# A change to a kernel

A Trainium2 kernel in raw Bass. Each change is traced through the code before it is run; then its result is given, and at the end why.

## The inputs

From the reference program:

~~~python
D_MODEL = 1024
BATCH = 1
SEQ = 128
DEPTH = 2
DEC_BATCH = 1
DEC_SEQ = 512
PAST_LEN = 128
GRID_W = 64
BLOCK = 128
WINDOW = 128
ATTN_HEADS = 8
KV_HEADS = 2
GROUP = ATTN_HEADS // KV_HEADS
HEAD_DIM = 64
D_ATTN = ATTN_HEADS * HEAD_DIM
D_ATTN_IN = D_ATTN + 2 * KV_HEADS * HEAD_DIM
RWKV_HEADS = 8
RWKV_HEAD_DIM = 64
D_RWKV = RWKV_HEADS * RWKV_HEAD_DIM
LORA_W = 64
LORA_A = 64
LORA_G = 128
D_RWKV_IN = 3 * D_RWKV + 2 * LORA_W + 2 * LORA_A + LORA_G
D_IN_AB = D_ATTN_IN + D_RWKV_IN
SHIFT_WIDTH = 3
ROPE_BASE = 10000.0
D_CONV = D_MODEL
CONV_WIDTH = 31
PEER_HEADS = 8
N_KEYS = 128
N_EXPERTS = N_KEYS * N_KEYS
D_QUERY = 256
PEER_TOPK = 16
N_EVEN = (DEPTH + 1) // 2
N_ODD = DEPTH // 2
RMS_EPS = 1e-6
LN_EPS = 1e-5
GN_EPS = 64e-5
kernel_name = 'hybrid_diffusion_prefix_trunk_step'
~~~

The reference program's inputs, by name, type and shape:

~~~text
x_prompt: float32 [1, 128, 1024]
x_sample: float32 [1, 512, 1024]
cache_k: float32 [1, 1, 128, 2, 64]
cache_v: float32 [1, 1, 128, 2, 64]
state_rwkv: float32 [1, 1, 2, 8, 64, 64]
c: float32 [1, 1024]
c_ctx: float32 [1024]
mod_w: float32 [2, 1024, 6144]
mod_b: float32 [2, 6144]
norm_g: float32 [2, 2, 1024]
ab_w_in: float32 [1, 1024, 2688]
ab_w_out: float32 [1, 1024, 1024]
ab_sink: float32 [1, 8]
ab_shift_w: float32 [1, 3, 1920]
ab_k_k: float32 [1, 512]
ab_k_a: float32 [1, 512]
ab_r_k: float32 [1, 512]
ab_w0: float32 [1, 2, 512]
ab_w2: float32 [1, 2, 64, 512]
ab_a0: float32 [1, 2, 512]
ab_a2: float32 [1, 2, 64, 512]
ab_g2: float32 [1, 128, 512]
ab_gn_g: float32 [1, 512]
ab_gn_b: float32 [1, 512]
cv_w_pw1: float32 [1, 1024, 2048]
cv_b_pw1: float32 [1, 2048]
cv_w_dw: float32 [1, 31, 1024]
cv_b_dw: float32 [1, 1024]
cv_ln_g: float32 [1, 1024]
cv_ln_b: float32 [1, 1024]
cv_w_pw2: float32 [1, 1024, 1024]
cv_b_pw2: float32 [1, 1024]
peer_w_q: float32 [2, 1024, 2048]
peer_keys: float32 [2, 2, 8, 128, 128]
peer_u: float32 [2, 16384, 1024]
peer_v: float32 [2, 16384, 1024]
final_g: float32 [1024]
~~~

## The kernel

This version passes the check below. Parts that the changes do not touch are left out, as marked.

~~~python
from contextlib import ExitStack
import numpy as np
import concourse.bass as bass
from concourse import mybir
F32 = mybir.dt.float32
U32 = mybir.dt.uint32
ALU = mybir.AluOpType
ACT = mybir.ActivationFunctionType
AXX = mybir.AxisListType.X
P = 128
D = 1024
KD = D // P
T_CTX, T_LAT = 128, 512
T = T_CTX + T_LAT
NT = T // P
DEPTH = 2
HEADS, KV, HD = 8, 2, 64
D_ATTN = HEADS * HD
D_AIN = D_ATTN + 2 * KV * HD
D_RW = 512
NCC = D_RW // P
# ... lines 22 to 27 left out
CH = 64
NEG = -1.0e30
LOW = -3.0e38
SQ = 384
# ... lines 32 to 82 left out
    reset = np.ones((P, T), np.float32)
# ... lines 84 to 100 left out
    def step(ins, wait=True):
        n[0] += 1
        ins.then_inc(sem, 1)
        if wait:
            eng.wait_ge(sem, n[0])
        return n[0]
    return step
def phase_modulation(K):
    nc, io = K.nc, K.io
    NCH = 6 * D // 512
    RING = 4
    with ExitStack() as mem:
        sb = lambda n, s, d=F32: mem.enter_context(nc.sbuf_tensor(n, s, d))
# ... lines 114 to 116 left out
        bias = sb("mod_bias", [2, DEPTH * 6 * D])
        rows = sb("mod_rows", [2, DEPTH, 6, D])
        normg = sb("mod_normg", [2, DEPTH, 2, D])
        ps = mem.enter_context(nc.psum_tensor("mod_ps", [P, 8, 512], F32))
# ... lines 121 to 182 left out
        sb = lambda n, s, d=F32: mem.enter_context(nc.sbuf_tensor(tag + n, s, d))
        rows = sb("rows", [P, 2, 2, D])
# ... lines 185 to 188 left out
        ps = mem.enter_context(nc.psum_tensor(tag + "ps", [P, 8, 512], F32))
        rows_in, squares, mean_done, root_done = K.sem(tag + "rows_in"), K.sem(tag + "squares"), K.sem(tag + "mean"), K.sem(tag + "root")
# ... lines 191 to 237 left out
        sb = lambda n, s, d=F32: mem.enter_context(nc.sbuf_tensor(tag + n, s, d))
# ... lines 239 to 242 left out
        ps = mem.enter_context(nc.psum_tensor(tag + "ps", [P, 4, 1024], F32))
# ... lines 244 to 306 left out
def phase_experts(K, layer, h, scores, yacc):
# ... lines 308 to 310 left out
    R = 8
    G = TOPK
    with ExitStack() as mem:
        sb = lambda n, s, d=F32: mem.enter_context(nc.sbuf_tensor(tag + n, s, d))
# ... lines 315 to 339 left out
        ps = mem.enter_context(nc.psum_tensor(tag + "ps", [P, 4, D], F32))
# ... lines 341 to 345 left out
        carried = K.sem(tag + "carried")
# ... lines 347 to 350 left out
        with nc.Block() as block:
# ... lines 352 to 413 left out
            def _(dve):
                def choosing(i, par):
# ... lines 416 to 429 left out
                    V = nc.vector
# ... lines 431 to 574 left out
def phase_gate_add(K, layer, site, y, tag):
    nc = K.nc
    with ExitStack() as mem:
        rows = mem.enter_context(nc.sbuf_tensor(tag + "rows", [P, 2, D], F32))
# ... lines 579 to 595 left out
        sb = lambda n, s: mem.enter_context(nc.sbuf_tensor(f"peer{layer}_{n}", s, F32))
# ... lines 597 to 607 left out
VEC = {}
_at = 0
for _name, _n in VEC_ROWS:
    VEC[_name] = _at
# ... lines 612 to 614 left out
def phase_vectors(K):
    nc, io = K.nc, K.io
    with ExitStack() as mem:
        rows = mem.enter_context(nc.sbuf_tensor("vec_rows", [P, 3, P], F32))
        ps = mem.enter_context(nc.psum_tensor("vec_ps", [P, 3, P], F32))
# ... lines 620 to 645 left out
def phase_inproj(K, hT, qT, kT, vT, u):
# ... lines 647 to 651 left out
    with ExitStack() as mem:
        wring = mem.enter_context(nc.sbuf_tensor("in_wring", [P, RING, KD, P], F32))
        pad = mem.enter_context(nc.sbuf_tensor("in_pad", [P, RING, PAD], F32))
        ps = mem.enter_context(nc.psum_tensor("in_ps", [P, RING, 1024], F32))
# ... lines 656 to 659 left out
        with nc.Block() as block:
# ... lines 661 to 705 left out
            def _(dve):
                nc.vector.memset(pad[:], 0.0).then_inc(padded, RING)
                with dve.Fori(0, (NB - NA) // RING) as i:
                    for r in range(RING):
                        dve.wait_ge(copied, i * RING + (RING + NA + r + 1))
                        for tap in range(3):
                            for n, (c, width, start) in enumerate(segs):
                                dst = u[:, bass.ds(i * RING + r, 1), c:c + width].rearrange("p a t -> p (a t)")
                                src = pad[:, r, start + tap:start + tap + width]
# ... lines 715 to 717 left out
                                else:
                                    dve.wait_ge(conv_step, i * (RING * 6) + (r * 6 + 2 * (tap - 1) + n + 1))
                                    ins = nc.vector.scalar_tensor_tensor(dst, src, wt, dst, ALU.mult, ALU.add)
# ... lines 721 to 723 left out
def phase_attention(K, qT, kT, vT, mixT):
    nc, io, ident = K.nc, K.io, K.ident
    with ExitStack() as mem:
        sb = lambda n, s, d=F32: mem.enter_context(nc.sbuf_tensor("at_" + n, s, d))
# ... lines 728 to 740 left out
        blocks = [(4, [0]), (4, [None, 1, 2]), (0, [None, 1, 2, 3]), (0, [None, 2, 3, 4]), (0, [None, 3, 4])]
        items = [(t, c, g) for t in range(NT) for c in range(4) for g in range(2)]
        with nc.Block() as block:
# ... lines 744 to 756 left out
            def _(pe):
                for n in range(NT + 1):
                    src = vT[:, n * P:(n + 1) * P] if n < NT else kT[:, 0:P]
# ... lines 760 to 764 left out
                for n in range(5):
                    if n >= 2:
                        pe.wait_ge(rot_step, 3 * (n - 1))
                    src = qT[:, n, T_CTX:T] if n < 4 else kT[:, T_CTX:T]
                    nc.tensor.matmul(ps_s[:, n % 2, :], perm[:], src, start=True, stop=True).then_inc(rot_done, 1)
                def scores(n):
# ... lines 771 to 773 left out
                    rows = slice(g * HD, (g + 1) * HD)
# ... lines 775 to 803 left out
                N = len(items)
# ... lines 805 to 812 left out
            def _(dve):
# ... lines 814 to 826 left out
                for n, (t, c, g) in enumerate(items):
# ... lines 828 to 833 left out
                    nc.vector.tensor_tensor_reduce(out=s[:, p, 0:width], in0=ps_s[:, p, 0:width], in1=mask[:, first * P:first * P + width], scale=1.0,
                                                   scalar=sink[:, g * 4 + c:g * 4 + c + 1], op0=ALU.add, op1=ALU.max,
# ... lines 836 to 839 left out
                    nc.vector.tensor_tensor(st[:, p, 4:5], st[:, p, 2:3], st[:, p, 3:4], ALU.add).then_inc(den_step, 1)
# ... lines 841 to 845 left out
            def _(act):
                act.wait_ge(kv_turned, 1)
                nc.scalar.copy(kvtok[:, 0:4, :].rearrange("p t c -> p (t c)"), ps_t[:, 0, :]).then_inc(kv_copied, 1)
                act.wait_ge(kv_turned, 2)
                nc.scalar.copy(kvtok[:, 4:6, :].rearrange("p t c -> p (t c)"), ps_t[:, 1, 0:2 * P]).then_inc(kv_copied, 1)
                nc.scalar.copy(kcT[:], ps_t[:, 1, 2 * P:3 * P]).then_inc(kv_copied, 1)
                def copy_p(n):
                    width = len(blocks[items[n][0]][1]) * P
# ... lines 854 to 856 left out
                    nc.scalar.copy(pT[:, n % 2, 0:width], ps_t[:, n % 2, 0:width]).then_inc(p_copied, 1)
                def copy_o(t):
                    act.wait_ge(o_done, 8 * (t + 1))
                    nc.scalar.copy(mixT[:, 0:4, t * P:(t + 1) * P], ps_o[:, t % 2, :].rearrange("p (c q) -> p c q", c=4)).then_inc(o_copied, 1)
                N = len(items)
                for n in range(N):
                    t, c, g = items[n]
                    p, width = n % 2, len(blocks[t][1]) * P
                    act.wait_ge(negated, n + 1)
                    nc.scalar.activation(s[:, p, 0:width], s[:, p, 0:width], ACT.Exp, bias=st[:, p, 1:2], accum_out=st[:, p, 2:3]).then_inc(expd, 1)
                    nc.scalar.activation(st[:, p, 3:4], sink[:, g * 4 + c:g * 4 + c + 1], ACT.Exp, bias=st[:, p, 1:2]).then_inc(expd, 1)
                    if n >= 1:
                        copy_p(n - 1)
                    if n >= 10 and n % 8 == 2:
                        copy_o(n // 8 - 1)
                copy_p(N - 1)
                copy_o(NT - 1)
def mm640(nc, ps, b, lhsT, rhs):
    nc.tensor.matmul(ps[:, b, SQ:512], lhsT, rhs[:, 0:T_CTX], start=True, stop=True)
    return nc.tensor.matmul(ps[:, b, 512:1024], lhsT, rhs[:, T_CTX:T], start=True, stop=True)
def phase_scan_prep(K, u, q1, q2, k1, k2, pc, mixT):
    nc, io = K.nc, K.io
    NCK = T // CH
    N = 2 * NCC
    with ExitStack() as mem:
        sb = lambda n, s, d=F32: mem.enter_context(nc.sbuf_tensor("sp_" + n, s, d))
# ... lines 883 to 894 stand in the diff
            def _(sp):
                sp.dma_start(w2[:], io["ab_w2"][0].rearrange("d r c -> (d r) c")).then_inc(S["par_in"], 16)
                sp.dma_start(a2[:], io["ab_a2"][0].rearrange("d r c -> (d r) c")).then_inc(S["par_in"], 16)
                sp.dma_start(g2[:], io["ab_g2"][0]).then_inc(S["par_in"], 16)
                sp.dma_start(hsum[:], K.const["headsum"]).then_inc(S["par_in"], 16)
# ... lines 900 to 1003 stand in the diff
        state_ready, state_turned, state_sent = (K.sem(f"sc{tag}_" + n) for n in ("state_ready", "state_turned", "state_sent"))
        pool_done, pe_done, act_done, dve_done = ([K.sem(f"sc{tag}_{e}{g}") for g in range(G)] for e in ("pool", "pe", "act", "dve"))
        LM = (1 + LEVELS) * 2 * G * CH // 2
        masks_set = K.sem(f"sc{tag}_masks_set")
# ... lines 1008 to 1014 stand in the diff
        after_act = lambda eng, g, i, k: eng.wait_ge(act_done[g], i * ACT_N + (ACT_N + k))
        after_dve = lambda eng, g, i, k: eng.wait_ge(dve_done[g], i * DVE_N + (DVE_N + k))
        after_pool = lambda eng, g, i, k: eng.wait_ge(pool_done[g], i * POOL_N + (POOL_N + k))
        start = lambda g, i: i * CH + first if g == 0 else i * (-CH) + (first + (chunks - 1) * CH)
        number = lambda g, i: i + first // CH if g == 0 else i * -1 + (first // CH + chunks - 1)
        with nc.Block() as block:
            def state_rows(dram, d, e):
                return dram[0, 0, d].rearrange("(c e) v k -> e v c k", e=2)[e]
            @block.sync
            def _(sp):
                sp.dma_start(smask[:].rearrange("p a g c -> p (a g c)"), K.const["scanmask"]).then_inc(const_in, 16)
                for n, buf in enumerate((AA, BD)):
                    sp.dma_start(buf[:].rearrange("p g w c t -> p (g w c t)")[:, 0:LM], K.const["levmask"][:, n * LM:(n + 1) * LM]).then_inc(const_in, 16)
                sp.dma_start(eye[:], K.const["eye64"]).then_inc(const_in, 16)
                if state_in is not None:
                    for d in range(G):
                        for e in range(2):
                            sp.dma_start(Sn[64 * e:64 * e + 64, d], state_rows(state_in, d, e)).then_inc(const_in, 16)
                if state_out is not None:
                    sp.wait_ge(state_sent, 1)
                    for d in range(G):
                        for e in range(2):
                            sp.dma_start(state_rows(state_out, d, e), W[64 * e:64 * e + 64, d]).then_inc(state_done, 16)
                    sp.wait_ge(state_done, 64)
            N_CONST = 64 + (64 if state_in is not None else 0)
            @block.gpsimd
            def _(pool):
# ... lines 1042 to 1057 stand in the diff
            @block.tensor
            def _(pe):
                def heads(g, r, *terms, n_chunk=0):
                    if n_chunk is not None:
                        pe.sem_inc(carried, 1)
                    for c in range(NCC):
                        for e in range(2):
                            rows = slice(64 * e, 64 * e + 64)
                            for n, (l, m) in enumerate(terms):
                                last = nc.tensor.matmul(region(g, r)[rows, c, :], l[rows] if l is eye else l[rows, g, c, :],
# ... lines 1068 to 1073 stand in the diff
                        for c in range(NCC):
                            for e in range(2):
                                rows = slice(64 * e, 64 * e + 64)
                                last = nc.tensor.matmul(region(g, 0)[rows, c, :], Sn[rows, g, c, :], eye[rows], start=True, stop=True)
                    last.then_inc(state_turned, 1)
                for g in range(G):
                    pe.sem_inc(pe_done[g], PE_N)
                pe.wait_ge(state_ready, 1)
                with pe.Fori(0, chunks) as i:
# ... lines 1083 to 1100 stand in the diff
                    for g in range(G):
                        after_act(pe, g, i, ACT_W + 1)
                        heads(g, 6, (XT, W))
                    for g in range(G):
                        after_act(pe, g, i, ACT_W + 2)
                        heads(g, 0, (S, q2c), (V, DT), (U, ET))
                        heads(g, 2, (k2T, V), (k1T, U), n_chunk=None)
                if state_out is not None:
                    for g in range(G):
                        pe.wait_ge(dve_done[g], DVE_N * (chunks + 1))
                        pe.wait_ge(act_done[g], ACT_N * (chunks + 1))
                        for c in range(NCC):
                            for e in range(2):
                                rows = slice(64 * e, 64 * e + 64)
                                last = nc.tensor.matmul(region(g, 0)[rows, c, :], S[rows, g, c, :], eye[rows], start=True, stop=True)
                    last.then_inc(state_turned, 1)
            @block.scalar
            def _(act):
                act.wait_ge(const_in, N_CONST)
                for g in range(G):
                    act.sem_inc(act_done[g], ACT_N)
# ... lines 1122 to 1128 stand in the diff
                            after_pe(act, g, i, 8 + 3 * l + 1)
                            nc.scalar.copy(M[:, g], region(g, 0)).then_inc(act_done[g], 1)
                    for g in range(G):
                        after_pe(act, g, i, PE_W + 1)
                        nc.scalar.copy(W[:, g], region(g, 4)).then_inc(act_done[g], 1)
                    for g in range(G):
                        after_pe(act, g, i, PE_W + 2)
# ... lines 1136 to 1142 stand in the diff
                    nc.scalar.copy(W[:], ps[:, :, 0, 0]).then_inc(state_sent, 1)
            @block.vector
            def _(dve):
                dve.wait_ge(const_in, N_CONST)
# ... lines 1147 to 1153 stand in the diff
                    dve.wait_ge(state_turned, 1)
                    nc.vector.tensor_copy(S[:], ps[:, :, 0, 0]).then_inc(state_ready, 1)
                for g in range(G):
                    dve.sem_inc(dve_done[g], DVE_N)
                dve.wait_ge(state_ready, 1)
                with dve.Fori(0, chunks) as i:
# ... lines 1160 to 1182 stand in the diff
                        after_dve(dve, g, i, DVE_S + 1)
                        nc.vector.tensor_tensor(S[:, g], Sn[:, g], pcc[:, g].unsqueeze(2).to_broadcast([P, NCC, CH]), ALU.mult).then_inc(dve_done[g], 1)
def phase_scan_out(K, u, q2, mixT):
    nc = K.nc
    with ExitStack() as mem:
        sb = lambda n, s, d=F32: mem.enter_context(nc.sbuf_tensor("so_" + n, s, d))
        hmean = sb("hmean", [P, P])
        y, sq, sd = sb("y", [P, NCC, T]), sb("sq", [P, NCC, T]), sb("sd", [P, NCC, T])
        ps = mem.enter_context(nc.psum_tensor("so_ps", [P, 4, 1024], F32))
        S = {n: K.sem("so_" + n) for n in ("hsum_in", "own", "mean_const", "y_done", "mean_done", "centred", "squared", "var_done", "root_done")}
        with nc.Block() as block:
            @block.sync
            def _(sp):
                sp.dma_start(hmean[:], K.const["headsum"]).then_inc(S["hsum_in"], 16)
            @block.tensor
            def _(pe):
                pe.wait_ge(S["mean_const"], 1)
                for cc in range(NCC):
# ... lines 1201 to 1203 left out
                    mm640(nc, ps, cc % 2, hmean[:], y[:, cc, :]).then_inc(S["mean_done"], 1)
                for cc in range(NCC):
                    pe.wait_ge(S["squared"], cc + 1)
                    if cc >= 2:
                        pe.wait_ge(S["root_done"], cc - 1)
                    mm640(nc, ps, 2 + cc % 2, hmean[:], sq[:, cc, :]).then_inc(S["var_done"], 1)
            @block.scalar
            def _(act):
                for cc in range(NCC):
                    act.wait_ge(S["centred"], cc + 1)
                    nc.scalar.activation(sq[:, cc, :], y[:, cc, :], ACT.Square).then_inc(S["squared"], 1)
                for cc in range(NCC):
                    act.wait_ge(S["var_done"], cc + 1)
                    nc.scalar.activation(sd[:, cc, :], ps[:, 2 + cc % 2, SQ:1024], ACT.Sqrt, bias=K.gneps[:, 0:1]).then_inc(S["root_done"], 1)
            @block.vector
            def _(dve):
                step = chain_on(dve, S["own"])
                dve.wait_ge(S["hsum_in"], 16)
                nc.vector.tensor_scalar(hmean[:], hmean[:], 1.0 / HD, None, ALU.mult).then_inc(S["mean_const"], 1)
                for cc in range(NCC):
                    nc.vector.tensor_tensor(y[:, cc, :], q2[:, 0, cc, :], q2[:, 1, cc, :], ALU.add).then_inc(S["y_done"], 1)
                for cc in range(NCC):
                    dve.wait_ge(S["mean_done"], cc + 1)
                    nc.vector.tensor_tensor(y[:, cc, :], y[:, cc, :], ps[:, cc % 2, SQ:1024], ALU.subtract).then_inc(S["centred"], 1)
                for cc in range(NCC):
                    g, b = (K.vec[:, VEC[n] + cc:VEC[n] + cc + 1] for n in ("ab_gn_g", "ab_gn_b"))
                    out = mixT[:, 4 + cc, :]
                    dve.wait_ge(S["root_done"], cc + 1)
                    step(nc.vector.reciprocal(sd[:, cc, :], sd[:, cc, :]))
# ... lines 1233 to 1236 left out
def phase_outproj(K, tag, srcT, load_w, w_total, layer, bias=None):
    nc = K.nc
    with ExitStack() as mem:
        sb = lambda n, s, d=F32: mem.enter_context(nc.sbuf_tensor(tag + n, s, d))
        w = sb("w", [P, KD, D])
        rows = sb("rows", [P, 2, D])
        brow = sb("brow", [P, D])
        y = sb("y", [P, NT, D])
        ps = mem.enter_context(nc.psum_tensor(tag + "ps", [P, 4, D], F32))
        w_in, rows_in, y_done, own = (K.sem(tag + n) for n in ("w_in", "rows_in", "y_done", "own"))
        gated = K.sem(tag + "gated")
        with nc.Block() as block:
# ... lines 1249 to 1267 left out
            def _(dve):
                step = chain_on(dve, own)
# ... lines 1270 to 1288 left out
def phase_mixer_even(K):
    nc = K.nc
    with ExitStack() as mem:
        sb = lambda s, n, shape: s.enter_context(nc.sbuf_tensor("ev_" + n, shape, F32))
        mixT = sb(mem, "mixT", [P, KD, T])
        with ExitStack() as mixing:
# ... lines 1295 to 1304 left out
            q1, q2, k1, k2 = (sb(mixing, n, [P, 2, NCC, T]) for n in ("q1", "q2", "k1", "k2"))
            pc = sb(mixing, "pc", [P, T // CH, 2, NCC])
# ... lines 1307 to 1313 left out
def phase_glu(K, hT, glu):
    nc, io = K.nc, K.io
    RING = 2
    with ExitStack() as mem:
        wring = mem.enter_context(nc.sbuf_tensor("gl_wring", [P, RING, 2, KD, P], F32))
        sg = mem.enter_context(nc.sbuf_tensor("gl_sg", [P, RING, T], F32))
        ps = mem.enter_context(nc.psum_tensor("gl_ps", [P, 2 * RING, 1024], F32))
        w_in = [K.sem(f"gl_w_in{r}") for r in range(RING)]
        block_done, sig_done, glu_done = (K.sem("gl_" + n) for n in ("block_done", "sig_done", "glu_done"))
        w = io["cv_w_pw1"][0].rearrange("(k p) n -> p k n", p=P)
        bias = VEC["cv_b_pw1"]
        with nc.Block() as block:
# ... lines 1326 to 1345 left out
            def _(act):
                with act.Fori(0, KD // RING) as i:
                    for r in range(RING):
                        act.wait_ge(block_done, i * RING + (RING + r + 1))
                        act.wait_ge(glu_done, i * RING + (r + 1))
                        nc.scalar.activation(sg[:, r, :], ps[:, 2 * r + 1, SQ:1024], ACT.Sigmoid,
                                             bias=K.vec[:, bass.ds(i * RING + (bias + KD + r), 1)]).then_inc(sig_done, 1)
            @block.vector
            def _(dve):
                nc.vector.memset(glu[:], 0.0).then_inc(glu_done, RING)
                dve.wait_ge(glu_done, RING)
                with dve.Fori(0, KD // RING) as i:
                    for r in range(RING):
                        dve.wait_ge(sig_done, i * RING + (r + 1))
                        for n, (c, width, start) in enumerate(CSEGS):
                            ins = nc.vector.scalar_tensor_tensor(
# ... lines 1362 to 1364 left out
def phase_depthwise(K, glu, cv):
    nc = K.nc
    NPE, RING = 3, 8
    with ExitStack() as mem:
        diag = mem.enter_context(nc.sbuf_tensor("dw_diag", [P, RING, P], F32))
        ps = mem.enter_context(nc.psum_tensor("dw_ps", [P, NPE, 1024], F32))
        diag_ready, tap_done, block_out, own = (K.sem("dw_" + n) for n in ("diag_ready", "tap_done", "block_out", "own"))
        tap_col = lambda w, c: K.vec[:, VEC_DW + w * KD + c:VEC_DW + w * KD + c + 1]
        with nc.Block() as block:
# ... lines 1374 to 1395 left out
            def _(dve):
                with dve.Fori(0, KD - NPE) as i:
                    for w in range(CONVW):
                        for n, (c, width, start) in enumerate(CSEGS):
                            dst = cv[:, bass.ds(i + NPE, 1), c:c + width].rearrange("p a t -> p (a t)")
                            src = glu[:, bass.ds(i + NPE, 1), start + w:start + w + width].rearrange("p a t -> p (a t)")
# ... lines 1402 to 1404 left out
                            else:
                                dve.wait_ge(own, i * (2 * CONVW) + (2 * (w - 1) + n + 1))
                                ins = nc.vector.scalar_tensor_tensor(dst, src, wt, dst, ALU.mult, ALU.add)
                            ins.then_inc(own, 1)
def phase_conv_norm(K, cv):
    nc = K.nc
    with ExitStack() as mem:
        sb = lambda n, s, d=F32: mem.enter_context(nc.sbuf_tensor("cn_" + n, s, d))
        mean = sb("mean", [P, P])
        sq = sb("sq", [P, KD, T])
        sd = sb("sd", [P, T])
        ps = mem.enter_context(nc.psum_tensor("cn_ps", [P, 2, 1024], F32))
        S = {n: K.sem("cn_" + n) for n in ("mean_const", "mean_done", "centred", "squared", "var_done", "root_done", "inverted", "scaled", "out")}
# ... lines 1418 to 1457 left out
        sb = lambda s, n, shape: s.enter_context(nc.sbuf_tensor("od_" + n, shape, F32))
# ... lines 1459 to 1468 left out
def phase_final(K):
    nc, x = K.nc, K.x
    with ExitStack() as mem:
        sb = lambda n, s: mem.enter_context(nc.sbuf_tensor("fin_" + n, s, F32))
        g, y = sb("g", [P, D]), sb("y", [P, NT, D])
        ss, ms, rt, rstd = (sb(n, [P, NT]) for n in ("ss", "ms", "rt", "rstd"))
        g_in, squares, mean_done, root_done, inverted, y_done, out = (K.sem("fin_" + n) for n in ("g_in", "squares", "mean", "root", "inverted", "y", "out"))
# ... lines 1476 to 1510 left out
        K = Ctx(nc, io)
        K.const, K.outs, K.dump = const, outs, dump
        sb = lambda n, s, d=F32: stack.enter_context(nc.sbuf_tensor(n, s, d))
        K.x = sb("x", [P, NT, D])
        K.ident = sb("ident", [P, P])
        K.vec = sb("vec", [P, P + 2 * TAP_ROWS])
        K.gneps = sb("gneps", [P, 2])
        K.modrows = nc.dram_tensor("modrows", (2, DEPTH * 6 * D), F32, kind="Internal").ap()
# ... lines 1519 to 1553 left out
~~~

## The check

Each version is built for the chip and then run in the instruction-level simulator with its race detector on. The run must end, and the outputs must be finite and agree with the reference within bounds. A version can fail by a data race, a semaphore race, a deadlock, NaN or inf, wrong values, a read of memory that it has not written, or a refusal by the build. The simulator fills memory that was never written with NaN and refuses most reads of bytes that still belong to an earlier tile.

## Change 1, to the kernel above

~~~diff
--- before.py
+++ after.py
@@ -883,12 +883,13 @@
         w2, a2, g2 = sb("w2", [P, D_RW]), sb("a2", [P, D_RW]), sb("g2", [P, D_RW])
         hsum, reset = sb("hsum", [P, P]), sb("reset", [P, T])
         oneka, rkh = sb("oneka", [P, NCC]), sb("rkh", [P, NCC])
-        kh, sq, nrm, a, kt, ktsum = (sb(n, [P, T]) for n in ("kh", "sq", "nrm", "a", "kt", "ktsum"))
-        ld, cs, ce, en = (sb(n, [P, T]) for n in ("ld", "cs", "ce", "en"))
+        nrm, kt, ktsum = (sb(n, [P, T]) for n in ("nrm", "kt", "ktsum"))
+        kh, a, ld, cs, ce, en = (sb(n, [P, 2, T]) for n in ("kh", "a", "ld", "cs", "ce", "en"))
         ps = mem.enter_context(nc.psum_tensor("sp_ps", [P, 4, 1024], F32))
         S = {n: K.sem("sp_" + n) for n in ("par_in", "own", "lora_done", "kk_done", "sq_done", "n2_done", "root_done",
                                            "z_done", "az_done", "sig_done", "a_done", "c_ready", "exps_done", "ops_done",
-                                           "g_done", "g_copied", "bonus_prod", "bonus_sum")}
+                                           "g_done", "g_copied", "bonus_prod", "bonus_sum", "bonus_read", "kh_done")}
+        RATE = float(np.exp(-0.5))
         vcol = lambda name, j: K.vec[:, VEC[name] + j:VEC[name] + j + 1]
         with nc.Block() as block:
             @block.sync
@@ -900,104 +901,158 @@
                 sp.dma_start(reset[:], K.const["reset"]).then_inc(S["par_in"], 16)
             @block.tensor
             def _(pe):
+                def gates(n):
+                    cols, rows = slice(n // 2 * P, (n // 2 + 1) * P), slice(64 * (n % 2), 64 * (n % 2) + 64)
+                    if n:
+                        pe.wait_ge(S["sig_done"], n)
+                        pe.wait_ge(S["a_done"], n)
+                    mm640(nc, ps, 1, w2[rows, cols], u[rows, 12, :]).then_inc(S["z_done"], 1)
+                    mm640(nc, ps, 2, a2[rows, cols], u[rows, 13, :]).then_inc(S["az_done"], 1)
+                def norms(cc):
+                    pe.wait_ge(S["sq_done"], cc + 1)
+                    mm640(nc, ps, 0, hsum[:], nrm).then_inc(S["n2_done"], 1)
+                def bonus(cc):
+                    pe.wait_ge(S["g_copied"], cc + 1)
+                    pe.wait_ge(S["bonus_prod"], cc + 1)
+                    mm640(nc, ps, 3, hsum[:], kt).then_inc(S["bonus_sum"], 1)
                 pe.wait_ge(S["par_in"], 80)
                 pe.wait_ge(S["lora_done"], 2)
-                for cc in range(NCC):
-                    cols = slice(cc * P, (cc + 1) * P)
-                    pe.wait_ge(S["sq_done"], cc + 1)
-                    mm640(nc, ps, 0, hsum[:], sq).then_inc(S["n2_done"], 1)
-                    for d in range(2):
-                        n, rows = 2 * cc + d, slice(64 * d, 64 * d + 64)
-                        if n:
-                            pe.wait_ge(S["sig_done"], n)
-                            pe.wait_ge(S["a_done"], n)
-                        mm640(nc, ps, 1, w2[rows, cols], u[rows, 12, :]).then_inc(S["z_done"], 1)
-                        mm640(nc, ps, 2, a2[rows, cols], u[rows, 13, :]).then_inc(S["az_done"], 1)
-                    if cc:
-                        pe.wait_ge(S["g_copied"], cc)
-                    mm640(nc, ps, 3, g2[:, cols], u[:, 14, :]).then_inc(S["g_done"], 1)
-                    pe.wait_ge(S["bonus_prod"], cc + 1)
-                    mm640(nc, ps, 0, hsum[:], ktsum).then_inc(S["bonus_sum"], 1)
+                norms(0)
+                gates(0)
+                for n in range(N):
+                    cc, d = n // 2, n % 2
+                    if n + 1 < N:
+                        gates(n + 1)
+                    if d == 0:
+                        if cc + 1 < NCC:
+                            norms(cc + 1)
+                        if cc:
+                            bonus(cc - 1)
+                    else:
+                        if cc:
+                            pe.wait_ge(S["bonus_read"], cc)
+                        mm640(nc, ps, 3, g2[:, cc * P:(cc + 1) * P], u[:, 14, :]).then_inc(S["g_done"], 1)
+                bonus(NCC - 1)
             @block.scalar
             def _(act):
+                def root(cc):
+                    act.wait_ge(S["kk_done"], cc + 1)
+                    if cc:
+                        act.wait_ge(S["kh_done"], cc)
+                    nc.scalar.activation(nrm[:], kh[:, cc % 2, :], ACT.Square).then_inc(S["sq_done"], 1)
+                    act.wait_ge(S["n2_done"], cc + 1)
+                    nc.scalar.activation(nrm[:], ps[:, 0, SQ:1024], ACT.Sqrt).then_inc(S["root_done"], 1)
+                def gates(n):
+                    cc, d, p = n // 2, n % 2, n % 2
+                    act.wait_ge(S["z_done"], n + 1)
+                    if n >= 2:
+                        act.wait_ge(S["ops_done"], n - 1)
+                    nc.scalar.activation(ld[:, p, :], ps[:, 1, SQ:1024], ACT.Sigmoid, bias=vcol("ab_w0", 4 * d + cc)).then_inc(S["sig_done"], 1)
+                    act.wait_ge(S["az_done"], n + 1)
+                    nc.scalar.activation(a[:, p, :], ps[:, 2, SQ:1024], ACT.Sigmoid, bias=vcol("ab_a0", 4 * d + cc)).then_inc(S["a_done"], 1)
                 nc.scalar.activation(u[:, 12, :], u[:, 12, :], ACT.Tanh).then_inc(S["lora_done"], 1)
                 nc.scalar.activation(u[:, 14, :], u[:, 14, :], ACT.Sigmoid).then_inc(S["lora_done"], 1)
-                for cc in range(NCC):
-                    act.wait_ge(S["kk_done"], cc + 1)
-                    nc.scalar.activation(sq[:], kh[:], ACT.Square).then_inc(S["sq_done"], 1)
-                    act.wait_ge(S["n2_done"], cc + 1)
-                    nc.scalar.activation(nrm[:], ps[:, 0, SQ:1024], ACT.Sqrt).then_inc(S["root_done"], 1)
-                    for d in range(2):
-                        n = 2 * cc + d
-                        if n:
-                            act.wait_ge(S["ops_done"], n)
-                        act.wait_ge(S["z_done"], n + 1)
-                        nc.scalar.activation(ld[:], ps[:, 1, SQ:1024], ACT.Sigmoid, bias=vcol("ab_w0", 4 * d + cc)).then_inc(S["sig_done"], 1)
-                        act.wait_ge(S["az_done"], n + 1)
-                        nc.scalar.activation(a[:], ps[:, 2, SQ:1024], ACT.Sigmoid, bias=vcol("ab_a0", 4 * d + cc)).then_inc(S["a_done"], 1)
-                        act.wait_ge(S["c_ready"], n + 1)
-                        nc.scalar.activation(ce[:], ce[:], ACT.Exp).then_inc(S["exps_done"], 1)
-                        nc.scalar.activation(en[:], cs[:], ACT.Exp, scale=-1.0).then_inc(S["exps_done"], 1)
-                        nc.scalar.activation(q2[:, d, cc, :], cs[:], ACT.Exp).then_inc(S["exps_done"], 1)
-                    act.wait_ge(S["g_done"], cc + 1)
-                    nc.scalar.copy(mixT[:, 4 + cc, :], ps[:, 3, SQ:1024]).then_inc(S["g_copied"], 1)
+                root(0)
+                gates(0)
+                for n in range(N):
+                    cc, d, p = n // 2, n % 2, n % 2
+                    if n + 1 < N:
+                        gates(n + 1)
+                    act.wait_ge(S["c_ready"], n + 1)
+                    nc.scalar.activation(ce[:, p, :], ce[:, p, :], ACT.Exp, scale=-RATE).then_inc(S["exps_done"], 1)
+                    nc.scalar.activation(en[:, p, :], cs[:, p, :], ACT.Exp, scale=RATE).then_inc(S["exps_done"], 1)
+                    nc.scalar.activation(q2[:, d, cc, :], cs[:, p, :], ACT.Exp, scale=-RATE).then_inc(S["exps_done"], 1)
+                    if d == 0:
+                        if cc + 1 < NCC:
+                            root(cc + 1)
+                    else:
+                        act.wait_ge(S["g_done"], cc + 1)
+                        nc.scalar.copy(mixT[:, 4 + cc, :], ps[:, 3, SQ:1024]).then_inc(S["g_copied"], 1)
             @block.vector
             def _(dve):
                 step = chain_on(dve, S["own"])
-                step(nc.vector.tensor_scalar(oneka[:], K.vec[:, VEC["ab_k_a"]:VEC["ab_k_a"] + NCC], -1.0, 1.0, ALU.mult, ALU.add), False)
-                step(nc.vector.tensor_scalar(rkh[:], K.vec[:, VEC["ab_r_k"]:VEC["ab_r_k"] + NCC], 0.5, None, ALU.mult))
-                dve.wait_ge(S["par_in"], 80)
-                for cc in range(NCC):
-                    r, k, v = u[:, cc, :], u[:, 4 + cc, :], u[:, 8 + cc, :]
-                    nc.vector.tensor_scalar(kh[:], k, vcol("ab_k_k", cc), None, ALU.mult).then_inc(S["kk_done"], 1)
+                rkv = lambda cc: (u[:, cc, :], u[:, 4 + cc, :], u[:, 8 + cc, :])
+                def scaled_keys(cc):
+                    nc.vector.tensor_scalar(kh[:, cc % 2, :], rkv(cc)[1], vcol("ab_k_k", cc), None, ALU.mult).then_inc(S["kk_done"], 1)
+                def unit_keys(cc):
                     dve.wait_ge(S["root_done"], cc + 1)
                     step(nc.vector.tensor_scalar(nrm[:], nrm[:], 1e-12, None, ALU.max))
                     step(nc.vector.reciprocal(nrm[:], nrm[:]))
-                    step(nc.vector.tensor_tensor(kh[:], kh[:], nrm[:], ALU.mult))
-                    for d in range(2):
-                        n = 2 * cc + d
-                        kd = ktsum if d == 0 else kt
-                        dve.wait_ge(S["sig_done"], n + 1)
-                        step(nc.vector.tensor_scalar(ld[:], ld[:], -float(np.exp(-0.5)), None, ALU.mult))
-                        step(nc.vector.tensor_tensor_scan(cs[:], reset[:], ld[:], 0.0, ALU.mult, ALU.add))
+                    nc.vector.tensor_tensor(kh[:, cc % 2, :], kh[:, cc % 2, :], nrm[:], ALU.mult).then_inc(S["kh_done"], 1)
+                    dve.wait_ge(S["kh_done"], cc + 1)
+                def decays(n):
+                    p = n % 2
+                    dve.wait_ge(S["sig_done"], n + 1)
+                    step(nc.vector.tensor_tensor_scan(cs[:, p, :], reset[:], ld[:, p, :], 0.0, ALU.mult, ALU.add))
+                    if p == 0:
+                        nc.vector.tensor_tensor(ce[:, p, :], cs[:, p, :], ld[:, p, :], ALU.subtract).then_inc(S["c_ready"], 1)
+                    else:
+                        c3, e3 = (b[:, p, :].rearrange("p (n c) -> p n c", c=CH) for b in (cs, ce))
+                        step(nc.vector.tensor_tensor(e3, c3[:, :, CH - 1:CH].to_broadcast([P, NCK, CH]), c3, ALU.subtract))
+                        nc.vector.tensor_tensor(cs[:, p, :], ce[:, p, :], ld[:, p, :], ALU.add).then_inc(S["c_ready"], 1)
+                def operands(n):
+                    cc, d, p = n // 2, n % 2, n % 2
+                    r, k, _ = rkv(cc)
+                    kd = ktsum if d == 0 else kt
+                    dve.wait_ge(S["a_done"], n + 1)
+                    step(nc.vector.tensor_scalar(kd[:], a[:, p, :], vcol("ab_k_a", cc), oneka[:, cc:cc + 1], ALU.mult, ALU.add), False)
+                    step(nc.vector.tensor_tensor(a[:, p, :], a[:, p, :], kh[:, cc % 2, :], ALU.mult))
+                    step(nc.vector.tensor_tensor(kd[:], kd[:], k, ALU.mult))
+                    dve.wait_ge(S["exps_done"], 3 * (n + 1))
+                    last = CH - 1 if d == 0 else 0
+                    step(nc.vector.tensor_copy(pc[:, :, d, cc], q2[:, d, cc, :].rearrange("p (n c) -> p n c", c=CH)[:, :, last]), False)
+                    step(nc.vector.tensor_tensor(k1[:, d, cc, :], a[:, p, :], en[:, p, :], ALU.mult), False)
+                    step(nc.vector.tensor_tensor(k2[:, d, cc, :], kd[:], en[:, p, :], ALU.mult), False)
+                    step(nc.vector.tensor_tensor(q1[:, d, cc, :], kh[:, cc % 2, :], ce[:, p, :], ALU.mult))
+                    nc.vector.tensor_tensor(q2[:, d, cc, :], q2[:, d, cc, :], r, ALU.mult).then_inc(S["ops_done"], 1)
+                def bonus(cc):
+                    r, _, v = rkv(cc)
+                    dve.wait_ge(S["bonus_sum"], cc + 1)
+                    nc.vector.tensor_tensor(r, ps[:, 3, SQ:1024], v, ALU.mult).then_inc(S["bonus_read"], 1)
+                step(nc.vector.tensor_scalar(oneka[:], K.vec[:, VEC["ab_k_a"]:VEC["ab_k_a"] + NCC], -1.0, 1.0, ALU.mult, ALU.add), False)
+                step(nc.vector.tensor_scalar(rkh[:], K.vec[:, VEC["ab_r_k"]:VEC["ab_r_k"] + NCC], 0.5, None, ALU.mult))
+                scaled_keys(0)
+                dve.wait_ge(S["par_in"], 80)
+                unit_keys(0)
+                decays(0)
+                for n in range(N):
+                    cc, d = n // 2, n % 2
+                    if cc + 1 < NCC:
                         if d == 0:
-                            nc.vector.tensor_tensor(ce[:], cs[:], ld[:], ALU.subtract).then_inc(S["c_ready"], 1)
+                            scaled_keys(cc + 1)
                         else:
-                            c3, e3 = (b[:].rearrange("p (n c) -> p n c", c=CH) for b in (cs, ce))
-                            step(nc.vector.tensor_tensor(e3, c3[:, :, CH - 1:CH].to_broadcast([P, NCK, CH]), c3, ALU.subtract))
-                            nc.vector.tensor_tensor(cs[:], ce[:], ld[:], ALU.add).then_inc(S["c_ready"], 1)
-                        dve.wait_ge(S["a_done"], n + 1)
-                        step(nc.vector.tensor_scalar(kd[:], a[:], vcol("ab_k_a", cc), oneka[:, cc:cc + 1], ALU.mult, ALU.add), False)
-                        step(nc.vector.tensor_tensor(a[:], a[:], kh[:], ALU.mult))
-                        step(nc.vector.tensor_tensor(kd[:], kd[:], k, ALU.mult))
-                        dve.wait_ge(S["exps_done"], 3 * (n + 1))
-                        last = CH - 1 if d == 0 else 0
-                        step(nc.vector.tensor_copy(pc[:, :, d, cc], q2[:, d, cc, :].rearrange("p (n c) -> p n c", c=CH)[:, :, last]), False)
-                        step(nc.vector.tensor_tensor(k1[:, d, cc, :], a[:], en[:], ALU.mult), False)
-                        step(nc.vector.tensor_tensor(k2[:, d, cc, :], kd[:], en[:], ALU.mult), False)
-                        step(nc.vector.tensor_tensor(q1[:, d, cc, :], kh[:], ce[:], ALU.mult))
-                        nc.vector.tensor_tensor(q2[:, d, cc, :], q2[:, d, cc, :], r, ALU.mult).then_inc(S["ops_done"], 1)
-                    dve.wait_ge(S["ops_done"], 2 * cc + 2)
-                    step(nc.vector.tensor_tensor(ktsum[:], ktsum[:], kt[:], ALU.add))
-                    nc.vector.scalar_tensor_tensor(ktsum[:], ktsum[:], rkh[:, cc:cc + 1], r, ALU.mult, ALU.mult).then_inc(S["bonus_prod"], 1)
-                    dve.wait_ge(S["bonus_sum"], cc + 1)
-                    step(nc.vector.tensor_tensor(r, ps[:, 0, SQ:1024], v, ALU.mult))
+                            unit_keys(cc + 1)
+                    if n + 1 < N:
+                        decays(n + 1)
+                    operands(n)
+                    if d == 0:
+                        if cc:
+                            bonus(cc - 1)
+                    else:
+                        dve.wait_ge(S["ops_done"], n + 1)
+                        step(nc.vector.tensor_tensor(ktsum[:], ktsum[:], kt[:], ALU.add))
+                        nc.vector.scalar_tensor_tensor(kt[:], ktsum[:], rkh[:, cc:cc + 1], rkv(cc)[0], ALU.mult, ALU.mult).then_inc(S["bonus_prod"], 1)
+                bonus(NCC - 1)
 def phase_scan(K, tag, first, chunks, u, q1, q2, k1, k2, pc, state_in, state_out):
     nc = K.nc
     G = 2
     LEVELS = 5
-    PE_N, ACT_N, DVE_N, POOL_N = 8 + 3 * LEVELS + 4, 2 + LEVELS + 3, 5 + LEVELS + 2, 8
+    PE_N, ACT_N, DVE_N, POOL_N = 8 + 3 * LEVELS - 1 + 4, 2 + LEVELS + 3, 5 + LEVELS + 2, 14
     with ExitStack() as mem:
         sb = lambda n, s=(P, G, NCC, CH), d=F32: mem.enter_context(nc.sbuf_tensor(f"sc{tag}_{n}", list(s), d))
-        q1c, q2c, k1c, k2c, vc = sb("q1c"), sb("q2c"), sb("k1c"), sb("k2c"), sb("vc")
+        q1c, q2c, k1c = sb("q1c"), sb("q2c"), sb("k1c")
         pair = (P, G, 2, NCC, CH)
+        blocks = (P, G, NCC, 2, CH)
+        q1b, k1b, k2b, vb = sb("q1b", blocks), sb("k1b", blocks), sb("k2b", blocks), sb("vb", blocks)
         AA, BD, XX = sb("AA", pair), sb("BD", pair), sb("XX", pair)
         A, AT, BT, DT, X, XT = (b[:, :, w] for b in (AA, BD, XX) for w in range(2))
-        ET, V, k1T, k2T = sb("ET"), sb("V"), sb("k1T"), sb("k2T")
-        M, W, U, S, Sn = sb("M"), sb("W"), sb("U"), sb("S"), sb("Sn")
+        ET, k1T, k2T = sb("ET"), sb("k1T"), sb("k2T")
+        M, U, S = sb("M"), sb("U"), sb("S")
+        W, Sn = A, M
         pcc = sb("pcc", (P, G, NCC))
-        eye = sb("eye", (P, CH))
-        smask = sb("smask", (P, 5, G, CH))
+        smask = u[:, 12, :].rearrange("p (a g c) -> p a g c", a=5, g=G)
+        eye = u[:, 13, 0:CH]
+        V = u[:, 14, 0:G * NCC * CH].rearrange("p (g c t) -> p g c t", g=G, c=NCC)
         lmask = sb("lmask", (P, 1 + LEVELS, 2, G, CH), mybir.dt.uint8)
         ps = mem.enter_context(nc.psum_tensor(f"sc{tag}_ps", [P, G, 4, 2, NCC, CH], F32))
         const_in = K.sem(f"sc{tag}_const_in")
@@ -1008,7 +1063,7 @@
         carried = K.sem(f"sc{tag}_carried")
         state_done = K.sem(f"sc{tag}_state_done")
         region = lambda g, r: ps[:, g, r // 2, r % 2]
-        PE_W = 8 + 3 * LEVELS
+        PE_W = 8 + 3 * LEVELS - 1
         ACT_W = 2 + LEVELS
         DVE_S = 5 + LEVELS
         after_pe = lambda eng, g, i, k: eng.wait_ge(pe_done[g], i * PE_N + (PE_N + k))
@@ -1042,16 +1097,31 @@
                 pool.wait_ge(const_in, N_CONST)
                 for g in range(G):
                     pool.sem_inc(pool_done[g], POOL_N)
+                pool.wait_ge(masks_set, 6)
                 with pool.Fori(0, chunks) as i:
+                    for g in range(G):
+                        cols = bass.ds(start(g, i), CH)
+                        after_pe(pool, g, i, -PE_N + 8)
+                        for both in range(G):
+                            after_pool(pool, both, i, 0 if both >= g else 8)
+                        pool.sem_inc(carried, 1)
+                        for buf, src in ((vb, u[:, 8:12]), (k1b, k1[:, g]), (k2b, k2[:, g]), (q1b, q1[:, g])):
+                            for e in range(2):
+                                rows = slice(64 * e, 64 * e + 64)
+                                nc.gpsimd.tensor_copy(buf[rows, g, :, e, :], src[rows, :, cols]).then_inc(pool_done[g], 1)
+                    for g in range(G):
+                        for both in range(G):
+                            after_pool(pool, both, i, 8)
+                        pool.sem_inc(carried, 1)
+                        nc.gpsimd.tensor_copy(k1c[:, g], k1[:, g, :, bass.ds(start(g, i), CH)]).then_inc(pool_done[g], 1)
                     for g in range(G):
                         cols, num = bass.ds(start(g, i), CH), number(g, i)
                         after_pe(pool, g, i, -PE_N + PE_W + 3)
-                        nc.gpsimd.tensor_copy(k1c[:, g], k1[:, g, :, cols]).then_inc(pool_done[g], 1)
-                        nc.gpsimd.tensor_copy(k2c[:, g], k2[:, g, :, cols]).then_inc(pool_done[g], 1)
+                        pool.sem_inc(carried, 1)
                         nc.gpsimd.tensor_copy(q1c[:, g], q1[:, g, :, cols]).then_inc(pool_done[g], 1)
                         nc.gpsimd.tensor_copy(q2c[:, g], q2[:, g, :, cols]).then_inc(pool_done[g], 1)
-                        nc.gpsimd.tensor_copy(vc[:, g], u[:, 8:12, cols]).then_inc(pool_done[g], 1)
                         after_dve(pool, g, i, 0)
+                        pool.sem_inc(carried, 1)
                         nc.gpsimd.tensor_copy(pcc[:, g], pc[:, bass.ds(num, 1), g, :].rearrange("p a c -> p (a c)")).then_inc(pool_done[g], 1)
                         for buf in (X, XT):
                             nc.gpsimd.tensor_copy(buf[:, g], eye[:].unsqueeze(1).to_broadcast([P, NCC, CH])).then_inc(pool_done[g], 1)
@@ -1068,6 +1138,11 @@
                                                         m[rows] if m is eye else m[rows, g, c, :],
                                                         start=(n == 0), stop=(n == len(terms) - 1))
                     last.then_inc(pe_done[g], 1)
+                def pairs(g, r, b, m):
+                    for c in range(NCC):
+                        last = nc.tensor.matmul(region(g, r)[:, c, :], b[:, g, c].rearrange("p e t -> p (e t)"),
+                                                m[:] if m is eye else m[:, g, c, :], start=True, stop=True)
+                    last.then_inc(pe_done[g], 1)
                 pe.wait_ge(const_in, N_CONST)
                 if state_in is not None:
                     for g in range(G):
@@ -1083,18 +1158,23 @@
                     for g in range(G):
                         after_act(pe, g, i, 0)
                         after_dve(pe, g, i, 0)
-                        after_pool(pe, g, i, 5)
-                        heads(g, 0, (q1c, k1c))
-                        for r, term in enumerate(((k1c, q1c), (k2c, q1c), (k2c, q2c), (k1c, q2c), (vc, eye), (k1c, eye), (k2c, eye))):
-                            heads(g, 1 + r, term, n_chunk=None)
+                        after_pool(pe, g, i, 9)
+                        pe.sem_inc(carried, 1)
+                        for r, b, m in ((5, vb, eye), (6, k1b, eye), (7, k2b, eye), (0, q1b, k1c)):
+                            pairs(g, r, b, m)
+                        after_pool(pe, g, i, 11)
+                        pe.sem_inc(carried, 1)
+                        for r, b, m in ((1, k1b, q1c), (2, k2b, q1c), (3, k2b, q2c), (4, k1b, q2c)):
+                            pairs(g, r, b, m)
                     for l in range(LEVELS):
                         for g in range(G):
                             after_dve(pe, g, i, 5 + l)
                             heads(g, 0, (AT, X))
                         for g in range(G):
                             after_act(pe, g, i, 2 + l + 1)
-                            heads(g, 2, (XT, M))
-                            heads(g, 3, (M, XT), n_chunk=None)
+                            heads(g, 3, (M, XT))
+                            if l < LEVELS - 1:
+                                heads(g, 2, (XT, M), n_chunk=None)
                     for g in range(G):
                         after_dve(pe, g, i, DVE_S)
                         heads(g, 4, (q1c, S), (BT, V))
@@ -1122,7 +1202,7 @@
                 with act.Fori(0, chunks) as i:
                     for g in range(G):
                         for k, (buf, scale) in enumerate(((k1T, -1.0), (k2T, 1.0))):
-                            after_pe(act, g, i, 8)
+                            after_pe(act, g, i, 3)
                             nc.scalar.activation(buf[:, g], region(g, 6 + k), ACT.Copy, scale=scale).then_inc(act_done[g], 1)
                     for l in range(LEVELS):
                         for g in range(G):
@@ -1136,7 +1216,7 @@
                         nc.scalar.copy(U[:, g], region(g, 6)).then_inc(act_done[g], 1)
                     for g in range(G):
                         after_pe(act, g, i, PE_W + 3)
-                        after_pool(act, g, i, 4)
+                        after_pool(act, g, i, 11)
                         nc.scalar.copy(q2[:, g, :, bass.ds(start(g, i), CH)], region(g, 0)).then_inc(act_done[g], 1)
                 if state_out is not None:
                     act.wait_ge(state_turned, 1)
@@ -1147,7 +1227,9 @@
                 for n, buf in enumerate((AA, BD)):
                     nc.vector.tensor_copy(lmask[:].rearrange("p l w g c -> p (l w g c)")[:, n * LM:(n + 1) * LM],
                                           buf[:].rearrange("p g w c t -> p (g w c t)")[:, 0:LM]).then_inc(masks_set, 1)
-                dve.wait_ge(masks_set, 2)
+                for buf in (q1b, k1b, k2b, vb):
+                    nc.vector.memset(buf[:], 0.0).then_inc(masks_set, 1)
+                dve.wait_ge(masks_set, 6)
                 if state_in is None:
                     nc.vector.memset(S[:], 0.0).then_inc(state_ready, 1)
                 else:
@@ -1160,23 +1242,25 @@
                     for g in range(G):
                         both = lambda b: ps[:, g, b]
                         for k, buf in enumerate((AA, BD)):
-                            after_pe(dve, g, i, 2 * k + 2)
+                            after_pe(dve, g, i, 2 * k + 5)
                             nc.vector.tensor_tensor(buf[:, g], both(k), smask[:, 2 * k:2 * k + 2, g].unsqueeze(2).to_broadcast([P, 2, NCC, CH]),
                                                     ALU.mult).then_inc(dve_done[g], 1)
-                        after_pe(dve, g, i, 6)
+                        after_pe(dve, g, i, 8)
                         nc.vector.tensor_tensor(ET[:, g], region(g, 4), smask[:, 4, g].unsqueeze(1).to_broadcast([P, NCC, CH]), ALU.mult).then_inc(dve_done[g], 1)
                         nc.vector.tensor_copy(V[:, g], region(g, 5)).then_inc(dve_done[g], 1)
-                        after_pool(dve, g, i, 8)
+                        after_pool(dve, g, i, 14)
                         after_dve(dve, g, i, 1)
                         dve.sem_inc(carried, 1)
                         nc.vector.copy_predicated(XX[:, g], lmask[:, 0, :, g].unsqueeze(2).to_broadcast([P, 2, NCC, CH]), AA[:, g]).then_inc(dve_done[g], 1)
                     for l in range(LEVELS):
                         for g in range(G):
-                            after_pe(dve, g, i, 8 + 3 * l + 3)
+                            last = l == LEVELS - 1
+                            after_pe(dve, g, i, 8 + 3 * l + (2 if last else 3))
                             after_dve(dve, g, i, 5 + l)
                             dve.sem_inc(carried, 1)
-                            nc.vector.copy_predicated(XX[:, g], lmask[:, l + 1, :, g].unsqueeze(2).to_broadcast([P, 2, NCC, CH]),
-                                                      ps[:, g, 1]).then_inc(dve_done[g], 1)
+                            both = slice(1, 2) if last else slice(0, 2)
+                            nc.vector.copy_predicated(XX[:, g, both], lmask[:, l + 1, both, g].unsqueeze(2).to_broadcast([P, 2 - last, NCC, CH]),
+                                                      ps[:, g, 1, both]).then_inc(dve_done[g], 1)
                     for g in range(G):
                         after_pe(dve, g, i, PE_W + 4)
                         nc.vector.tensor_tensor(Sn[:, g], S[:, g], region(g, 2), ALU.add).then_inc(dve_done[g], 1)
~~~

### Trace

1. Hunks in order.
 - Prep allocation: `nrm, kt, ktsum` stay single; `kh, a, ld, cs, ce, en` become `[P, 2, T]`; `sq` goes; semaphores `bonus_read`, `kh_done` are added.
 - Prep PE, ACT and DVE streams are software pipelined; the bonus sum moves from `ps` slot 0 to slot 3; `-RATE` moves into the Exp scale.
 - Scan allocation: `q1b, k1b, k2b, vb` are new; `W, Sn = A, M`; `smask`, `eye`, `V` live in `u` rows 12 to 14; `PE_N`, `PE_W`, `POOL_N` change.
 - Pool gets block copies and a new order; PE gets `pairs` and drops one product in the last level; ACT and DVE wait numbers change; `masks_set` goes to 6.

2. Prep, trips n=0 to 3: is there a cycle?
 - n=0: PE `gates(1)` needs `sig_done` 1, `a_done` 1 from ACT `gates(0)`. ACT exps need `c_ready` 1 from DVE `decays(0)`. ACT `root(1)` needs `kk_done` 2 (DVE `scaled_keys(1)`, before `decays(1)`) and `kh_done` 1. PE `norms(1)` supplies `n2_done` 2.
 - n=1: DVE `unit_keys(1)` needs `root_done` 2, available. `decays(2)` needs `sig_done` 3; ACT `gates(2)` needs `z_done` 3 and `ops_done` 1, and `operands(0)` was issued in n=0. PE g product gives `g_done` 1.
 - n=2: PE `norms(2)`, then `bonus(0)` on `g_copied` 1 and `bonus_prod` 1, both from n=1. DVE `bonus(0)` follows `operands(2)`, whose exps do not need it.
 - n=3: PE waits `bonus_read` 1 before the next g product; it came in n=2.
 - Last, n=7: no `gates(8)`, g product on `bonus_read` 3 (n=6), then `bonus(3)` on both sides. No cycle.

3. Are the two-slot buffers reused too early? `gates(n)` overwrites `ld[p]`, `a[p]` after `ops_done` n-1, the end of `operands(n-2)`; the `ld` readers had also been covered by `c_ready` n-1, which ACT awaited. `en[p]` and `ce[p]` are covered by the same count. `decays(n)` overwrites `cs[p]` after `operands(n-2)` awaited `exps_done` 3(n-1).

4. `nrm` now holds both square and root. Square(cc) waits `kh_done` cc, after the last DVE reader; Sqrt waits `n2_done`, after PE's read. `kt` as bonus operand: PE reads it before `bonus_sum` cc+1, which DVE awaits at n=2cc+2, ahead of `operands(2cc+3)` writing `kt`. Slot 3 alternates through `g_copied`, `bonus_prod` and `bonus_read`.

5. `ktsum` is read by the `bonus_prod` instruction and rewritten by `operands(2cc+2)` on the same engine without a wait on that count. This is write after read on VectorE; the Trainium skill gives that queue as strict FIFO, and step waits of `decays` come between. Values that are read after a write do have a wait: the cumulative `own` counts, or `kh_done`. This is harmless.

6. Arithmetic: `ld` is now the positive sigmoid and the scan is linear, so `ce` scaled by `-RATE`, `cs` by `RATE` and `-RATE` give the old three exponentials.

7. Scan counts. PE: 8 pairs, levels 3,3,3,3,2 = 14, total 22 = `PE_W`; four more give 26 = `PE_N`. Pool: 8 block copies, k1c 9, q1c 10, q2c 11, pcc 12, X 13, XT 14 = `POOL_N`. PE waits 9 before regions 5,6,7,0 (uses k1c), and 11 before 1,2,3,4 (uses q1c, q2c). DVE still makes 5+5+2 = 12.

8. Evacuation waits: ACT needs regions 6, 7 after count 3. AA needs regions 0, 1 after 5; BD regions 2, 3 after 7; ET and V after 8. Bank collisions: bank 0 is read while PE writes banks 1 and 2; bank 3 is not written again until U; bank 1 is read at 7 while region 4 (bank 2) is written. Each g has its own four banks. Clean.

9. `pairs` algebra: `b[:, g, c]` is 128 x (e t) and zero off its own half, so output row (e,t) sums only half e, as `heads` did. Zeros come from four memsets; Pool waits `masks_set` 6, exactly 2 + 4 increments. Output is 64 fp32 columns inside one bank.

10. Block buffer reuse: Pool waits `i*26 + 8`. At i=0 the 26 preload meets it; at i=1, 34 means chunk 0's eight pairs are finished. `k1c` has no PE wait beside it, yet both g's waits were passed earlier on that queue, and its only reader is region 0 at count 4. `q1c`, `q2c` wait for `PE_W + 3`, their last use; X and XT end at `PE_W + 2`.

11. Pool's waits on `pool_done` itself: for g=0 both reach `14i+14`; for g=1 the first needs +8, already issued. Completion of earlier copies only; no cycle.

12. Alias `W = A`: A's only reader after AA is the first `copy_predicated`; PE waits `after_dve 5`, ACT writes W after `PE_W + 1`. The next AA write waits PE count 5 of the following chunk, after PE read W. Closed.

13. Alias `Sn = M`: DVE writes after `PE_W + 4`, past PE's last M read; ACT's next M write needs PE's level 0, which follows `after_dve(pe, g, i, 0)`, so S has been formed. The initial state DMA into M precedes all levels through `const_in`.

14. Last level: only XT is updated from `ps[:, g, 1, 1:2]`, after `8+12+2 = 22`. Does anything read X afterwards? Only `(XT, W)`. `2 - last` is 1, matching the slice.

15. `u` rows: smask 5·2·64 = 640 = T, eye 64, V 512. Rows 12 to 14 were last read as LoRA inputs in prep's block; the scan reads `u[:, 8:12]`. Both scans reload the constants.

16. Space. Visible: x 20480, ident 512, mixT 20480, u 15·2560 = 38400, q1..k2 81920, pc 320, gneps 8; vec is 1504 if there are 124 tap rows. Total 163624. Scan: 23·2048 + 32 + 1536 = 48672, giving 212296 against about 208 KiB. Prep gives 163624 + 6144 + 512 + 2560 + 32 + 38400 = 211272. Both fit, narrowly; other buffers of the left-out lines cannot be added.

17. No fault found. The riskiest access is the Pool prefetch into the block buffers, closed by `after_pe(pool, g, i, -PE_N + 8)`; the residual risk is the narrow space. The forecast is that it passes.

Verdict before the run: it passes the check (chance of passing: 83 in 100).

### Result

The version passed the check.

## Why change 1 passed

A near version failed with a data race:

~~~text
RaceCondition: Serialization hazard (Pool instruction with Q7 core 0 reading SBUF partitions 64-79 then Pool instruction with Q7 core 4 reading SBUF partitions 64-79): the earlier instruction is Pool instruction #12 and engine Pool is only synchronized with Pool instructions through #4 when the current instruction issues; two Q7 cores both reading, or both writing, the same 16 SBUF partitions at the same time can corrupt data and hang the Pool engine (seen on trn2 hardware). Make the Pool engine wait for the earlier instruction's completion before it issues the current one.
Earlier instruction:
[cut]
~~~

From that version to this one:

~~~diff
--- before.py
+++ after.py
@@ -1103,4 +1103,6 @@
                         cols = bass.ds(start(g, i), CH)
                         after_pe(pool, g, i, -PE_N + 8)
+                        for both in range(G):
+                            after_pool(pool, both, i, 0 if both >= g else 8)
                         pool.sem_inc(carried, 1)
                         for buf, src in ((vb, u[:, 8:12]), (k1b, k1[:, g]), (k2b, k2[:, g]), (q1b, q1[:, g])):
@@ -1108,11 +1110,17 @@
                                 rows = slice(64 * e, 64 * e + 64)
                                 nc.gpsimd.tensor_copy(buf[rows, g, :, e, :], src[rows, :, cols]).then_inc(pool_done[g], 1)
-                        nc.gpsimd.tensor_copy(k1c[:, g], k1[:, g, :, cols]).then_inc(pool_done[g], 1)
+                    for g in range(G):
+                        for both in range(G):
+                            after_pool(pool, both, i, 8)
+                        pool.sem_inc(carried, 1)
+                        nc.gpsimd.tensor_copy(k1c[:, g], k1[:, g, :, bass.ds(start(g, i), CH)]).then_inc(pool_done[g], 1)
                     for g in range(G):
                         cols, num = bass.ds(start(g, i), CH), number(g, i)
                         after_pe(pool, g, i, -PE_N + PE_W + 3)
+                        pool.sem_inc(carried, 1)
                         nc.gpsimd.tensor_copy(q1c[:, g], q1[:, g, :, cols]).then_inc(pool_done[g], 1)
                         nc.gpsimd.tensor_copy(q2c[:, g], q2[:, g, :, cols]).then_inc(pool_done[g], 1)
                         after_dve(pool, g, i, 0)
+                        pool.sem_inc(carried, 1)
                         nc.gpsimd.tensor_copy(pcc[:, g], pc[:, bass.ds(num, 1), g, :].rearrange("p a c -> p (a c)")).then_inc(pool_done[g], 1)
                         for buf in (X, XT):
~~~

The weakest place is Pool's mix of half-height and full-height copies. In `nc.gpsimd.tensor_copy(buf[rows, g, :, e, :], src[rows, :, cols])` with e=1 the operand starts at partition 64, so Q7 core 0 serves 64-79. In the full copy into `k1c[:, g]`, core 4 serves 64-79. Pool does not order its cores between instructions: the GPSIMD page of the Trainium skill states that consecutive instructions are no barrier. The message supplies the deciding rule: two cores both reading, or both writing, the same 16 partitions must be separated by a completion wait.

In the near version `k1c` followed the eight half copies with no wait. Only an e=1 half copy puts core 0 on 64-79, so the message's order, core 0 then core 4, is such a half copy followed by a full one. The printed part does not name operands, but `k1c` is the first full copy after the halves.

Here `k1c` moves after both groups' halves, behind `after_pool(pool, both, i, 8)`. That demands 14i+22 on both counters, so all sixteen half copies are complete. The opposite order, full copies then the next chunk's halves, is closed by `0 if both >= g else 8`: for g=0 both counters must reach 14i+14, everything from the previous chunk.

On a chip. No chip run of this version is shown, and a pass in the simulator leaves that open.

The trace in hindsight. The forecast was right, but the real risk was only partly closed. Step 11 recounts the waits before the half copies correctly, yet treats them only as a cycle question; it never asks which core serves partitions 64-79 and leaves out the wait of 8 before `k1c`. Step 17 names the prefetch and `after_pe(pool, g, i, -PE_N + 8)`, which orders Pool after PE, not `k1c` after the half copies of the same chunk.

Step 10 is false in "`q1c`, `q2c` wait for `PE_W + 3`, their last use": that holds for `q2c`, while `q1c` is last read by `heads(g, 4, (q1c, S), (BT, V))`, count `PE_W + 1`. The wait covers both. The same step's "X and XT end at `PE_W + 2`" holds for XT only: PE last reads X in the last level's `heads(g, 0, (AT, X))`, count `PE_W - 1`, which the wait also covers.

Step 16 rested on an assumed 124 tap rows and unseen buffers; the pass settles its space doubt.

To carry over. When a Pool stream mixes copies starting at partition 64 with full-height copies, work out which Q7 core serves each 16 partitions in every operand.
